# A change to a kernel

A Trainium2 kernel in raw Bass. Each change is traced through the code before it is run; then its result is given, and at the end why.

## The inputs

From the reference program:

~~~python
D_MODEL = 1024
BATCH = 1
SEQ = 256
DEPTH = 2
D_MIX = D_MODEL
D_A = D_MIX // 4
H_A = 4
HD_A = D_A // H_A
CHUNK = 128
D_B = D_MIX // 2
H_B = 4
DH_B = D_B // (2 * H_B)
D_C = D_MIX // 4
G_C = 4
GD_C = D_C // G_C
POOL_WINDOWS = (2, 4, 8, 16)
D_IN = 2 * D_A + 3 * D_B + D_C
Q_BLOCK = 128
NUM_BUCKETS = 32
MAX_EXACT = NUM_BUCKETS // 2
MAX_DISTANCE = 128
D_FF = 2816
N_EXPERTS = 8
TOP_K = 2
D_FF_EXPERT = 3584
N_DENSE = (DEPTH + 1) // 2
N_MOE = DEPTH // 2
ALPHA = (2 * DEPTH) ** 0.25
BETA = (8 * DEPTH) ** -0.25
EPS = 1e-5
F32 = jnp.float32
BRANCH_W = D_MODEL // 2
N_BRANCH = 3
NSA_HEADS = 8
NSA_GROUPS = 2
NSA_HPG = NSA_HEADS // NSA_GROUPS
NSA_DH = BRANCH_W // NSA_HEADS
NSA_KV = NSA_GROUPS * NSA_DH
CMP_BLOCK = 32
CMP_STRIDE = 16
CMP_HIDDEN = 2 * NSA_DH
SEL_BLOCK = 64
SEL_TOPK = 8
WINDOW = 512
RET_HEADS = 4
RET_DV = BRANCH_W // RET_HEADS
RET_DK = RET_DV // 2
RET_CHUNK = 128
ROPE_BASE = 10000.0
CONV_CH = BRANCH_W
CONV_WIDTH = 31
REL_BUCKETS = 32
def setup_inputs(seed=0):
    out = dict(first_inputs(seed))
    for name, value in second_inputs(seed + 1).items():
        if name != "x":
            out[name + "_2"] = value
    return out
def setup_inputs(seed=0):
    import zlib
    import numpy as np
    out = dict(_drawn_inputs(seed))
    spreads = {}
    factors = {'gmlp_bs': 6.241,
     'diff_subln_g': 4.886,
     'cmp_pe_k_2': 3.604,
     'ret_gn_2': 2.932,
     'conv_b_2': 2.988,
     'conv_ln_b_2': 6.472}
    for name, (base, spread) in spreads.items():
        noise = np.random.default_rng([zlib.crc32(name.encode()), seed]).standard_normal(out[name].shape)
        drawn = base * np.exp(spread * noise) if base else spread * noise
        out[name] = jnp.asarray(drawn.astype(out[name].dtype))
    for name, factor in factors.items():
        out[name] = (out[name] * factor).astype(out[name].dtype)
    return out
~~~

## The kernel

This version passes the check below. Parts that the changes do not touch are left out, as marked.

~~~python
import math
import numpy as np
import concourse.bass as bass
from concourse import mybir
from contextlib import ExitStack
F32 = mybir.dt.float32
F32R = mybir.dt.float32r
I32 = mybir.dt.int32
U32 = mybir.dt.uint32
ALU = mybir.AluOpType
ACT = mybir.ActivationFunctionType
AX = mybir.AxisListType
P = 128
SEQ, D = 256, 1024
TB = SEQ // P
KC = D // P
DEPTH = 2
# ... lines 18 to 27 left out
ALPHA = (2 * DEPTH) ** 0.25
# ... lines 29 to 39 left out
MANY, LARGE = N_EXP // 2, 2
# ... lines 41 to 153 left out
CHOOSE_AT, GATHER_AT = 13, (18, 19, 20, 21, 22, 23, 24, 26)
ADDED_CHOOSE_AT, ADDED_GATHER_AT = 11, (13, 14, 15, 16, 20, 21, 22, 23)
LARGE_CHOOSE_AT, LARGE_GATHER_AT = 9, (11, 12, 15, 16, 19, 20, 23, 24)
# ... lines 157 to 160 left out
GAIN_LENT = [(0, STEP_FIRST[LARGE], 1),
             (GAIN_OPEN + EXPERT_OWN, N_EXP * MOE_UNITS - MOE_UNITS // 2, GAIN_OPEN)]
EXPERTS = Ring(ROUNDS * MOE_UNITS, (EXPERT_OWN + 1) * [[(0, ROUNDS * MOE_UNITS, 0)]] + [GAIN_LENT])
GAIN_FREE = 1 + EXPERTS.last[EXPERT_OWN + 1]
def gathers(r):
    return r <= LARGE or few(r) and r != N_EXP - 1
def gathered_by(r):
    if not gathers(r):
        return []
    return [r] if r >= N_EXP else [r + 1] if r <= LARGE else [r + 1, r + 2]
def few(r):
    return r % 2 == 1 or r >= N_EXP
def lots(r):
    if few(r):
        return [(4 * FEW, FEW, column_of(r), False, 1) if r >= N_EXP else (FEW, FEW, column_of(r), False, int(r == LARGE + 3))]
    return [(2 * FEW, CAP, column_of(r), True, 0)] + ([(4 * FEW, FEW, ROUNDS, False, 1)] if r == LARGE else [])
def gathered_lots(r):
    return [lot for q in gathered_by(r) for lot in lots(q)]
def stationary(lot):
    at, cols = lot[0:2]
    first = at - cols if at < 2 * FEW else at
    return slice(first, first + P)
def gather_columns(lots_):
    first, end = min(lot[0] for lot in lots_), max(lot[0] + lot[1] for lot in lots_)
    return slice(first, max(end, first + P))
def outputs_before(r):
    return 2 * r + (2 if r > LARGE else 0)
def few_before(r):
    return sum(few(q) or q == LARGE for q in range(r))
def column_of(r):
    return r if r >= N_EXP else MANY + r // 2 if few(r) else r // 2
def step_units(s):
    if s > N_EXP:
        return [(s - 1, m) for m in range(MOE_UNITS)]
    units = []
    for i in range(FIRST_UNITS):
        if s < N_EXP:
            units.append((s, i))
        if s > 0:
            units += [(s - 1, FIRST_UNITS + k) for k in back_after(s, i)]
    return units
def back_after(s, i):
    if s in (LARGE + 1, N_EXP):
        return [i // 2] if i % 2 else []
    if i == FIRST_UNITS - 1:
        return [BACK_UNITS - 1]
    return [i // 2 - 1] if i >= 2 and i % 2 == 0 else []
def scatter_at(r):
    return (2, 3) if r == LARGE else SCATTER_AT
def first_place(r, i):
    if r == LARGE:
        m, k = divmod(i % (2 * TILE_UNITS), TILE_UNITS)
        return [i // (2 * TILE_UNITS)], m, k, [m]
    if i < PAIRED:
        pair, at = divmod(i, 2 * PAIR_UNITS)
        m, k = divmod(at, PAIR_UNITS)
        banks = [0, 1] if r == LARGE + 1 else [2 * m, 2 * m + 1]
        return [2 * pair, 2 * pair + 1], m, k, banks
    m, k = divmod(i - PAIRED, TILE_UNITS)
    return [LAST_TILE], m, k, [m if r == LARGE + 1 else 2 * m]
def closes(r, i):
    return first_place(r, i)[2] == (PAIR_UNITS if r != LARGE and i < PAIRED else TILE_UNITS) - 1
def gathers_within(r):
    return gathers(r) and r < N_EXP - 1
def turned_after(r, i):
    if r == LARGE:
        return [i // 4 - 1] if i >= 5 and i % 4 == 1 else []
    if r == LARGE + 1:
        return []
    return [i // 4 - 2, i // 4 - 1] if i >= 9 and i % 8 == 1 else []
def adds_up(r):
    return r in (LARGE, LARGE + 1)
def added_after(r, i):
    if r == LARGE:
        return [i // 4 - 1] if i >= 6 and i % 4 == 2 else []
    return [i // 4 - 2 + i % 8 - 1] if r == LARGE + 1 and i >= 9 and i % 8 in (1, 2) else []
def lows_after(r, i):
    if i < 2 or not (few(r) or r == LARGE):
        return []
    if not adds_up(r):
# ... lines 241 to 249 stand in the diff
    if r is None or not (few(r) or r == LARGE):
        return None
    return TAIL_AT + 2 + (r == LARGE)
def rounds(eng, body, routed, extra, ids=False):
    named = []
    for s in range(N_EXP + 1):
        if s == N_EXP - 1:
            eng.wait_ge(routed, 2)
            active = [eng.value_load(extra[0:1, j:j + 1], min_val=0, max_val=1) for j in range(EXTRA)]
            if ids:
                named += [eng.value_load(extra[0:1, EXTRA + j:EXTRA + j + 1], min_val=0, max_val=N_EXP - 1)
                          for j in range(EXTRA)]
        body(s, named)
    def further(j):
        if j < EXTRA:
            with eng.If(active[j]):
                body(N_EXP + 1 + j, named)
                further(j + 1)
    further(0)
def wait(eng, sem, value):
    if not isinstance(value, int) or value > 0:
        eng.wait_ge(sem, value)
def build(nc, A, out):
    ctx = ExitStack()
    with ctx:
        def sb(name, shape, dt=F32, where=ctx):
            return where.enter_context(nc.sbuf_tensor(name, shape, dt))
        def shared(name, shape, where=ctx):
            with ExitStack() as first:
                plain = sb(name, shape, F32, first)
            return plain, sb(name + "_parts", shape, F32R, where)
        def sem(name):
            return ctx.enter_context(nc.semaphore(name))
        units_, units_low = shared("units", [P, (UNITS + 1) * 1024])
        high_ = sb("high", [P, HIGHS * 1024], F32R)
        def part(v, i, cols=1024):
            return v[:, i * cols:(i + 1) * cols]
        ring, lows, highs = ([part(v, i) for i in range(n)]
                             for v, n in ((units_, UNITS + 1), (units_low, UNITS + 1), (high_, HIGHS)))
        x, x_low = shared("x_sb", [P, TB, D])
        nat, nat_parts = shared("nat", [P, TB, D])
        acts = sb("acts", [P, 2, KC, SEQ], F32R)
        act_t = [acts[:, i, :, :] for i in range(2)]
        acc = sb("acc", [P, TB, D])
        zbuf, zparts = shared("zbuf", [P, 8192])
        z = zbuf[:, :].rearrange("p (t b n) -> p t b n", t=8, b=TB)
        def hidden_parts(chunks):
            return [zparts[:, i * chunks * SEQ:(i + 1) * chunks * SEQ].rearrange("p (c t) -> p c t", t=SEQ)
                    for i in range(2)]
        hid1_t, hid2_t = hidden_parts(12), hidden_parts(16)
        gbuf, gparts = shared("gbuf", [P, 5120])
        hs = gbuf[:, 0:2048].rearrange("p (i b n) -> p i b n", i=2, b=TB)
        hu = gbuf[:, 2048:4096].rearrange("p (i b n) -> p i b n", i=2, b=TB)
        br_high = gparts[:, 0:3072].rearrange("p (r c t) -> p r c t", r=3, c=4)
        br_low = [zparts[:, t * 1024:(t + 1) * 1024].rearrange("p (c t) -> p c t", t=SEQ)
                  for t in (7, 4, 5)]
        br_t = [[br_high[:, r, :, :], br_low[r]] for r in range(3)]
        cmp_w1 = gbuf[:, 0:4096].rearrange("p (k l f) -> p k l f", k=2, l=CMP_BLOCK // 2)
        q_buf, q_parts = shared("q_buf", [P, 8 * SEQ])
        k_buf, k_parts = shared("k_buf", [P, 8 * SEQ])
        q_t, k_t = (v[0:64, :].rearrange("p (h t) -> p h t", h=8) for v in (q_buf, k_buf))
        sc, sc_parts = shared("sc", [P, 2, 2, SEQ])
        p_t = part(units_, UNITS).rearrange("p (i n) -> p i n", i=2)
        gain, gain_parts = shared("gain", [P, 3, D])
        bias2, bias2_parts = shared("bias2", [P, NSA_H, SEQ])
        consts = sb("consts_sb", [P, 768 + NSA_H])
        ident, triu, before, iota = (consts[:, i * P:(i + 1) * P] for i in range(4))
        rope_cos = consts[:, 512:576].rearrange("p (b d) -> p b d", b=TB)
        rope_sin = consts[:, 576:640].rearrange("p (b d) -> p b d", b=TB)
        flip = consts[:, 640:768]
        rows_of_head = consts[0:CMP_ROWS, 768:768 + NSA_H]
        ones = sb("ones", [P, P])
        half = sb("half", [P, 8])
        rs_in = sb("rs_in", [P, 8])
        rs_out = sb("rs_out", [P, 8])
        stats = sb("stats", [P, 8, 2, 6])
        mv = sb("mv", [P, 8, 2])
        small = sb("small", [P, 96])
        biasrow = acc[0:8, 0, :].rearrange("p (i n) -> p i n", i=2)
        rel1 = sb("rel1", [BUCKETS + 1, HEADS1])
# ... lines 330 to 367 left out
        onehot = acc[0:BUCKETS + 1, 1, 0:512]
# ... lines 369 to 485 left out
        o_cmp = acc[:, 0, :].rearrange("p (b n) -> p b n", b=TB)
        rot = acc[:, 1, :].rearrange("p (b h d) -> p b h d", b=TB, h=8)
# ... lines 488 to 765 left out
        def _(pe):
# ... lines 767 to 953 left out
            for l in range(DEPTH):
# ... lines 955 to 1069 left out
                else:
# ... lines 1071 to 1150 left out
                    def turn_tile(r, t):
# ... lines 1152 to 1158 left out
                        if few(r) and not adds_up(r):
# ... lines 1160 to 1321 left out
            for l in range(DEPTH):
# ... lines 1323 to 1519 left out
                wide(4, block_of(br_t[2]), tail=TAIL, early={TAIL: lambda: turn_first(acc, stage)})
                wide(KC, lhs_act, first=BLOCK0_UNITS, tail=TAIL, entry=(acc, stage),
# ... lines 1522 to 1530 left out
        def _(act):
# ... lines 1532 to 1629 left out
            for l in range(DEPTH):
# ... lines 1631 to 1669 left out
                else:
# ... lines 1671 to 1714 left out
                    def tile_in(r, t):
# ... lines 1716 to 1719 left out
                        if few(r) and not adds_up(r):
# ... lines 1721 to 1727 left out
                    def high_few(r, t):
                        if adds_up(r):
# ... lines 1730 to 1978 left out
        def _(dve):
# ... lines 1980 to 1984 left out
            def step(ins):
                n = C.own.take()
                ins.then_inc(SG[0].vec, 1)
                dve.wait_ge(SG[0].vec, n + 1)
# ... lines 1989 to 2143 left out
            def row_scales():
                for b in range(TB):
                    ins = V.tensor_tensor_reduce(out=acc[:, b, :], in0=x[:, b, :], in1=x[:, b, :], scale=1.0,
# ... lines 2147 to 2168 left out
            def final_norm(norm):
                gain_in(norm)
                row, at_half = gain[:, GAIN_ROW[norm], :], [slice(h * 512, (h + 1) * 512) for h in range(2)]
                for b in range(TB):
                    for h, at in enumerate(at_half):
                        add_half(b, h, 1.0)
                        sums_taken()
                        step(V.tensor_tensor_reduce(out=acc[:, b, at], in0=x[:, b, at], in1=x[:, b, at], scale=1.0,
# ... lines 2177 to 2197 left out
            for l in range(DEPTH):
# ... lines 2199 to 2355 left out
                if l == 0:
                    layer_norm(0, ALPHA)
                else:
# ... lines 2359 to 2365 left out
                    layer_norm(2, ALPHA, lambda: logits_at.extend([C.aux.take(), C.aux.take()]))
                if l == 0:
                    def hidden_in(t, width):
                        lows_of(hid1_t, 4 * t, width // P)
                    for i, part in enumerate(FF_PARTS):
# ... lines 2371 to 2383 left out
                        if i == 0:
                            add_sums(ALPHA)
# ... lines 2386 to 2492 left out
            def add_back(b):
                for h in range(2):
                    y = acc[:, b, h * 512:(h + 1) * 512]
                    evac(V.tensor_tensor(y, y, aux_in()[:, :], ALU.add))
            limit = [len(STREAM1) + N_EXP * MOE_UNITS]
            def passed(units):
                C.unit.take(units)
                split(min(C.unit.n + EXPERT_LEAD, limit[0]))
            def spare_in(*name):
                n = spare_at[name]
                dve.wait_ge(spare_full, n + 1)
                return spare[n % 2], spare_evac[n % 2]
            def add_spare(r, b):
                for h in range(2):
                    y = acc[:, b, h * 512:(h + 1) * 512]
                    bank, evacuated_ = spare_in("scattered", r, b, h)
                    V.tensor_tensor(y, y, bank[:, :], ALU.add).then_inc(evacuated_, 1)
            def tile_in(r, t):
                if not few(r):
                    bank, evacuated_ = spare_in("turned", r, t)
                    high, low = hidden_many(t)
                    dve.wait_ge(S.turned_high, C.turned.take() + 1)
                    V.tensor_tensor(low, bank[:, :].rearrange("p (c n) -> p c n", n=CAP), high,
                                    ALU.subtract).then_inc(evacuated_, 1)
                if few(r) and not adds_up(r):
                    bank, evacuated_ = spare_in("folded", r, t)
                    dve.wait_ge(few_silu, C.folded.take() + 1)
                    g = product_of(r, t)[0]
                    V.tensor_tensor(g, g, bank[:, 4 * FEW:8 * FEW].rearrange("p (c n) -> p c n", n=FEW),
                                    ALU.mult).then_inc(evacuated_, 1)
            def add_halves(r, t):
                banks = [spare_in("raw", r, t, m) for m in range(2)]
                for (bank, evacuated_), dst in zip(banks, product_of(r, t)):
                    V.tensor_reduce(dst, bank[:, :].rearrange("p (c i n) -> p c n i", c=4, i=2), AX.X,
                                    ALU.add).then_inc(evacuated_, 1)
                n = spare_at["raw", r, t, 1]
                dve.wait_ge(spare_evac[n % 2], n // 2 + 1)
                dve.wait_ge(few_silu, C.folded.take() + 1)
                silu, linear = product_of(r, t)
                V.tensor_tensor(silu, silu, linear, ALU.mult).then_inc(few_added, 1)
            def low_few(r, t):
                dve.wait_ge(few_high, C.few_turned.take() + 1)
                high, low = hidden_few(r, t)
                V.tensor_tensor(low, product_of(r, t)[0], high, ALU.subtract).then_inc(few_low, 1)
            def back_low(r):
                for h in range(2):
                    dve.wait_ge(ye_high_ready, C.back.take() + 1)
                    at = slice(h * 512, (h + 1) * 512)
                    V.scalar_tensor_tensor(ye_low[:, at], banks_of_out[out_bank(r, h)][:, :], gate_one, ye_high[:, at],
                                           ALU.mult, ALU.subtract).then_inc(ye_ready, 1)
            def gate_hidden(r, t, bank):
                dve.wait_ge(silu_ready, C.silu.take() + 1)
                silu = in_order(silu_of(r, t))
                V.tensor_tensor(silu, silu, pairs_of(tiles[bank]), ALU.mult).then_inc(S.gated, 1)
            def split_x(b):
                dve.wait_ge(x_high_ready, b + 1)
                V.tensor_tensor(x_low[:, b, :], x[:, b, :], x_high[:, b, :], ALU.subtract).then_inc(x_split, 1)
            def first_matrices(r, back, late):
                folds = few(r) or r == LARGE
                for i in range(FIRST_UNITS):
                    passed(1)
                    tiles_, m, _, banks = first_place(r, i)
                    if r == LARGE:
                        for t in lows_after(r, i):
                            low_few(r, t)
                    if closes(r, i) and m == 1 and not few(r):
                        dve.wait_ge(S.unit_done, C.unit.n)
                        for t, bank in zip(tiles_, banks):
                            gate_hidden(r, t, bank)
                    if back is not None:
                        passed(len(back_after(r, i)))
                    if i == TAIL_AT and back is not None:
                        tile_in(back, LAST_TILE)
                    if back is not None and i == tail_added_at(back):
                        add_halves(back, LAST_TILE)
                    if i == tail_low_at(back):
                        low_few(back, LAST_TILE)
                    if i in scatter_at(r) and late is not None:
                        add_spare(late, scatter_at(r).index(i))
                    for t in turned_after(r, i):
                        tile_in(r, t)
                    for t in added_after(r, i):
                        add_halves(r, t)
# ... lines 2576 to 2586 stand in the diff
                    if i == choose_at(r) and gathers_within(r):
                        choose(gathered_lots(r), rank)
                if back is not None and few(back):
                    back_low(back)
            def second_matrix(r, late):
                for k in range(BACK_UNITS):
                    passed(1)
                    if k == TAIL_AT:
                        tile_in(r, LAST_TILE)
                    if k == TAIL_AT + 2:
                        low_few(r, LAST_TILE)
                    if k in BACK_SCATTER and late is not None:
                        add_spare(late, BACK_SCATTER.index(k))
                back_low(r)
            def expert(s, _):
                if s < N_EXP:
                    first_matrices(s, s - 1 if s > 0 else None, s - 2 if s > 1 else None)
                elif s == N_EXP:
                    second_matrix(N_EXP - 1, N_EXP - 2)
                else:
                    limit[0] = C.unit.n + MOE_UNITS
                    choose(lots(s - 1), rank)
                    first_matrices(s - 1, None, s - 2)
                    second_matrix(s - 1, None)
            assert C.aux.n == AUX1
            choose(lots(0), rank_of)
            assert C.unit.n == len(STREAM1)
            split(len(STREAM1) + EXPERT_LEAD - 1)
            lows_gathered(lots(0))
            split(len(STREAM1) + EXPERT_LEAD)
            rounds(dve, expert, route_mask, extra)
            C, SG[0], STREAM[0] = Counts(), S2, STREAM2
            gain_in(3)
            gain_in(4)
            add_back(0)
            read_back()
            answer = ask_moments(0, acc)
            add_back(1)
            read_back()
            V.memset(small[:, 21:22], 0.0).then_inc(params_used, 1)
            normal_block(0, acc, answer, 4)
            next_units(2)
            block_in(0)
            answer = ask_moments(1, acc)
            next_units()
            normal_block(1, acc, answer, 4)
            half_in(1, 0)
            next_units(ENTRY2 - 1)
            half_in(1, 1)
            row_scales()
            next_units(ENTRY2)
            for l in range(DEPTH):
                t0 = C.tile.n
                C.tile.n += 2 * len(ORDER2)
                def evicted(t):
                    dve.wait_ge(S2.tile_evac, t0 + 2 * (ORDER2.index(t) + 1))
                used(KC // 2)
                for v in c_t:
                    ins = V.memset(v, 0.0)
                step(ins)
                used((EARLY2 - 1) * KC // 2)
                fills = iter(zip(FILL2, TAPS_FILL))
                dve.wait_ge(layer_loaded, 16 * PARAMS2 * (l + 1))
                turn_in(taps[:, :, :])
                bank = aux_in()
                for k in range(2):
                    V.tensor_copy(c_t[k][0:64, 2, 0:CMP_BLOCK], bank[0:64, k * 32:(k + 1) * 32])
                    ins = V.tensor_copy(c_t[k][64:128, 2, 0:CMP_BLOCK - 1], bank[0:64, k * 32 + 1:(k + 1) * 32])
                evac(ins)
                evicted(7)
                for b in range(TB):
                    V.tensor_tensor(z[:, 6, b, :], z[:, 6, b, :], z[:, 7, b, :], ALU.mult).then_inc(conv_in, 1)
                V.memset(u_t[:, :, 0:PAD], 0.0)
                used(next(fills)[0])
                for b in range(TB):
                    turn_in(u_t[:, :, PAD + b * P:PAD + (b + 1) * P])
                read_back()
                convolved = Tally()
                def taps_on(n):
                    for _ in range(n):
# ... lines 2667 to 2855 left out
                def branch_product(r, b, h):
                    bank, at = summed(b, h)
                    g = sig[2 * r + h][:, b, :]
                    taken(V.tensor_tensor(acc[:, b, at] if r == 0 else g, g, bank, ALU.mult))
# ... lines 2860 to 2865 left out
                def branch_sum(r, b, h):
                    total = acc[:, b, h * 512:(h + 1) * 512]
# ... lines 2868 to 2989 left out
~~~

## The check

Each version is built for the chip and then run in the instruction-level simulator with its race detector on. The run must end, and the outputs must be finite and agree with the reference within bounds. A version can fail by a data race, a semaphore race, a deadlock, NaN or inf, wrong values, a read of memory that it has not written, or a refusal by the build. The simulator fills memory that was never written with NaN and refuses most reads of bytes that still belong to an earlier tile. The race detector takes semaphore waits and drains, with what follows from them, as order. Queue order serves between TensorE's matmuls and transposes, except in the row-tile case below; on another engine it does not order a compute instruction's write after an earlier compute instruction's read, whatever the distance. It also counts as data races, when nothing orders them, two engines on one PSUM bank and 32-partition quadrant, reads included; two matmuls from different row tiles of one tiling mode into one bank and quadrant; and two Pool instructions in which different Q7 cores both read or both write the same 16 partitions, the cores being counted from each operand's start partition. A wait on an engine's compute instruction covers its earlier compute instructions. Most reads of SBUF or PSUM bytes last written under another tensor's name are refused, padding included.

## Change 1, to the kernel above

~~~diff
--- before.py
+++ after.py
@@ -241,9 +241,9 @@
         return turned_after(r, i - 2)
     return added_after(r, i - 2) + (added_after(r, i - 1) if i == FIRST_UNITS - 1 else [])
 def gather_at(r):
-    return LARGE_GATHER_AT if r == LARGE else ADDED_GATHER_AT if adds_up(r) else GATHER_AT
+    return LARGE_GATHER_AT if r == LARGE else ADDED_GATHER_AT if adds_up(r) or r == 0 else GATHER_AT
 def choose_at(r):
-    return LARGE_CHOOSE_AT if r == LARGE else ADDED_CHOOSE_AT if adds_up(r) else CHOOSE_AT + (2 if r == 0 else 0)
+    return LARGE_CHOOSE_AT if r == LARGE else ADDED_CHOOSE_AT if adds_up(r) or r == 0 else CHOOSE_AT
 def tail_added_at(r):
     return TAIL_AT + (r == LARGE) if adds_up(r) else None
 def tail_low_at(r):
@@ -2576,11 +2576,11 @@
                     if few(r):
                         for t in lows_after(r, i):
                             low_few(r, t)
-                    if r == 0 and i == 3:
+                    if r == 1 and i == 3:
                         V.tensor_scalar(acc[:, :, :], x[:, :, :], ALPHA, None, ALU.mult)
-                    if r == 0 and i in (7, 15):
-                        split_x((i - 7) // 8)
-                    if r == 0 and i == 11:
+                    if r == 0 and i in (3, 5):
+                        split_x((i - 3) // 2)
+                    if r == 0 and i == 7:
                         find_order()
                     if r == LARGE and i == 11:
                         find_extra()
~~~

### Trace

1. Hunks in order.
   - `gather_at(0)` goes from `GATHER_AT` (18 to 24, 26) to `ADDED_GATHER_AT` (13 to 16, 20 to 23).
   - `choose_at(0)` goes from 13 + 2 = 15 to 11.
   - On DVE, `acc = x * ALPHA` moves from round 0, i == 3 to round 1, i == 3.
   - `split_x(0)` and `split_x(1)` move from i 7 and 15 of round 0 to i 3 and 5. They touch `x_low`, `x`, `x_high`, `x_high_ready` and `x_split`.
   - `find_order()` moves from i 11 to i 7.

2. Index arithmetic. `(i - 3) // 2` gives 0 at i = 3 and 1 at i = 5, so the argument takes the same two values as `(i - 7) // 8` at 7 and 15. `dve.wait_ge(x_high_ready, b + 1)` therefore still asks for 1, then 2, and `x_split` still gets two increments in the same order.

3. Order of decision and use. In round 0, `find_order()` at 7 precedes `choose(gathered_lots(0), rank)` at 11, and the first gather slot is 13. `gathered_by(0)` is [1], so the choice is for round 1. Both splits (3, 5) precede slot 13. The dependency order is kept on DVE.

4. Is the new gather table long enough? Both tuples hold eight entries, and any loop over the function gets eight slots. The PE and ACT code that uses them, with their banks, is left out, and nothing is claimed of it.

5. Could `split_x(1)` at i = 5 wait on an ACT copy that itself waits for later DVE progress? The ACT code that increments `x_high_ready` is left out. No cycle can be shown from the printed lines, so this stays an open minor risk.

6. Who needs `acc` scaled? `add_spare(late, ...)` is the accumulator's user, with `late = s - 2 if s > 1`. Its first call is at s = 2, adding round 0's output at `scatter_at(2)` = (2, 3). The new scaling at s = 1, i = 3 lies a whole round earlier on DVE. As a target, `acc` is initialised in time.

7. Does its source still hold x at s = 1? The declaration is `x, x_low = shared("x_sb", [P, TB, D])`. In `shared`, `plain` is entered on the inner stack `first`. That stack closes at the end of the `with`, and only then does `return plain, sb(name + "_parts", shape, F32R, where)` allocate. The released space is taken again by a tensor of equal size, so `x_sb` and `x_sb_parts` occupy the same bytes: 2 * 1024 * 4 = 8192 per partition.

8. Hand run of DVE in the old order, round 0.
   - i = 3 reads both blocks of `x` into `acc`.
   - i = 7 performs `x_low[:, 0, :] = x[:, 0, :] - x_high[:, 0, :]` in place.
   - i = 15 does block 1.
   
   The scaling came before either overwrite.

9. Hand run in the new order.
   - s = 0, i = 3: the bytes of block 0 become the remainder x - x_high, under the name `x_sb_parts`.
   - s = 0, i = 5: the same for block 1.
   - s = 1, i = 3: `V.tensor_scalar(acc[:, :, :], x[:, :, :], ALPHA, None, ALU.mult)` reads all 8192 bytes under the name `x_sb`.
   
   Does something rewrite `x` in between? The printed DVE expert code has no write to `x`, and the remainder must persist because later rounds gather from it. No printed line closes this.

10. Consequence. The last writer of those bytes is `x_sb_parts`, so the read through `x_sb` is of another tensor's data, which the check refuses. Were it allowed, `acc` would begin as ALPHA times a tiny remainder and the residual would be lost.

11. Would a race be reported before it? The write and the read are both on DVE, a round apart. `gate_hidden` and `tile_in` wait on other engines' progress between them, and `find_order` and `choose` stand there too. `step` waits on the DVE's own increment, though the bodies of these two are left out. The refusal does not depend on timing; a race, as far as the printed lines show, is only possible.

12. Engine legality: `tensor_scalar` from SBUF to SBUF on VectorE is the same instruction as before. The move adds no new operand form.

13. Weighing. The certain fault is the read of `x` at round 1, i = 3, after both in-place splits. A hang through `x_high_ready` or a bank clash from the earlier gathers rests on unseen lines and ranks below. The forecast is a refused read of bytes that belong to `x_sb_parts`, with wrong values as the next candidate.

Verdict before the run: it reads memory that it has not written, or goes out of bounds (chance of passing: 3 in 100).

### Result

The version read memory that it had not written, or went out of bounds.

~~~text
RuntimeError: Attempt to read data for sbuf tensor x_sb (id: 9) accessed memory that's potentially conflicting with
  - x_sb_parts (line 276, 
~~~

## Trying a fix

Steps 7 to 10 found this fault: `x_sb` (id 9) is the scaling's source, and `x_sb_parts`, where the message is cut, holds the two remainders. A repair that keeps this one read of all of `x` must scale before `split_x(0)` and order its read ahead of that write, since DVE queue order does not serve there.

~~~diff
--- before.py
+++ after.py
@@ -2577,6 +2577,6 @@
                         for t in lows_after(r, i):
                             low_few(r, t)
-                    if r == 1 and i == 3:
-                        V.tensor_scalar(acc[:, :, :], x[:, :, :], ALPHA, None, ALU.mult)
+                    if r == 0 and i == 3:
+                        step(V.tensor_scalar(acc[:, :, :], x[:, :, :], ALPHA, None, ALU.mult))
                     if r == 0 and i in (3, 5):
                         split_x((i - 3) // 2)
~~~

The scaling returns to its old slot, where `x_sb` is still whole, and stands above `split_x(0)` in the loop body. `step` makes DVE wait for it, so the in-place write follows the read. The earlier splits, ordering, choice and gathers stay. The new risks are one more count on `SG[0].vec`, harmless if only DVE waits on it, and a bank or buffer clash of the earlier gathers in unseen code, which the first fault may have hidden. Chance of passing: 72 in 100.

The patched version passed the check.

The run confirms that scaling ahead of both splits cures the refused read; the patched version was not run on a chip. The splits at 3 and 5 and the earlier choose and gather slots stay and pass together, none tested alone. Given up are the move of the scaling to round 1 and, through `step`, the chance to go on before it completes. Whether that wait was needed was not run.

## Why change 1 failed

The rule is the check's own: most reads of bytes last written under another tensor's name are refused, and this one was. The old order met it by scaling at round 0, i = 3, before the splits at 7 and 15.

A chip would be harmed (not run): the code puts the remainder in those bytes, so `acc` would start as ALPHA times the remainder, without an error.

The trace in hindsight. Step 9 decided it, with steps 7 and 8 supplying the shared bytes and the old order. One distance is overstated: step 6 says the scaling "lies a whole round earlier", but from round 1, i = 3 to round 2, i = 2 is one unit short of a round. This does not affect the finding.

Steps 4 and 5 left the PE and ACT code open. The patched version keeps the earlier choose and gather slots and the splits at 3 and 5, and it passed, so neither the banks of the gathers nor a wait on `x_high_ready` makes it fail. In step 9, "must persist because later rounds gather from it" rests on left-out gather code.

To carry over. When a read and a write of bytes that have two names change places, whichever of them moved, check through which name the bytes were last written before the read. When the read stays first but either of them moves, check for two compute instructions, unless both are TensorE's matmuls or transposes, that a wait or a drain, or what follows from them, still orders the read before the write; their distance in the queue does not count.
